# A change to a kernel

A Trainium2 kernel in raw Bass. Each change is traced through the code before it is run; then its result is given, and at the end why.

## The inputs

From the reference program:

~~~python
D_MODEL = 2048
BATCH = 1
SEQ = 256
DEPTH = 1
CHUNK = 64
N_META = 16
Q_BLOCK = 128
N_BRANCH = 2
BRANCH_WIDTH = D_MODEL // 2
HD_A = 128
H_A = BRANCH_WIDTH // HD_A
KV_A = H_A // 2
ROT_A = HD_A // 4
H_IDX = D_MODEL // 128
D_IDX = 64
ROT_IDX = D_IDX // 4
TOPK_MAX = 256
DK_B = 128
H_B = BRANCH_WIDTH // DK_B
DV_B = BRANCH_WIDTH // H_B
ROPE_THETA = 500000.0
EPS = 1e-6
SPLIT_SIZES = (H_A * HD_A, KV_A * HD_A, KV_A * HD_A, BRANCH_WIDTH,
               H_IDX * D_IDX, D_IDX, H_IDX,
               H_B * DK_B, H_B * DK_B, H_B * DV_B, BRANCH_WIDTH,
               N_BRANCH * D_MODEL)
N_IN = sum(SPLIT_SIZES)
GRID_W = 64
HEAD_DIM = 128
N_Q_HEADS = 8
N_KV_HEADS = 2
Q_PER_KV = N_Q_HEADS // N_KV_HEADS
ATTN_W = N_Q_HEADS * HEAD_DIM
KV_W = N_KV_HEADS * HEAD_DIM
ROPE_THETA_2 = 10000.0
HYENA_W = D_MODEL - ATTN_W
HYENA_GROUPS = 8
HYENA_ORDER = 2
SHORT_TAPS = 3
FILTER_EMB = 33
FILTER_HIDDEN = 64
DECAY_TARGET = 1e-2
FAST_DECAY_PCT = 0.3
def setup_inputs(seed=0):
    out = dict(first_inputs(seed))
    for name, value in second_inputs(seed + 1).items():
        if name != "x":
            out[name + "_2"] = value
    return out
def setup_inputs(seed=0):
    import zlib
    import numpy as np
    out = dict(_drawn_inputs(seed))
    spreads = {}
    factors = {'hgrn_lb_logits': 8.0,
     'norm_g': 3.246,
     'q_norm_g': 8.0,
     'k_norm_g': 8.0,
     'idx_k_norm_g': 5.973,
     'hgrn_out_norm_g': 17.35,
     'b_gate_2': 64.0,
     'hy_conv_b_2': 52.792,
     'flt_b1_2': 64.0,
     'flt_b2_2': 64.0,
     'flt_b3_2': 64.0,
     'flt_freq_2': 64.0,
     'q_norm_g_2': 37.091,
     'k_norm_g_2': 28.661,
     'mix_norm_g_2': 2.901,
     'flt_w1_2': 8.0,
     'flt_w2_2': 8.0,
     'flt_w3_2': 8.0,
     'flt_w4_2': 8.0,
     'ffn_norm_g_2': 8.0}
    for name, (base, spread) in spreads.items():
        noise = np.random.default_rng([zlib.crc32(name.encode()), seed]).standard_normal(out[name].shape)
        drawn = base * np.exp(spread * noise) if base else spread * noise
        out[name] = __import__('jax').numpy.asarray(drawn.astype(out[name].dtype))
    for name, factor in factors.items():
        out[name] = (out[name] * factor).astype(out[name].dtype)
    return out
~~~

## The kernel

This version passes the check below. Parts that the changes do not touch are left out, as marked.

~~~python
import math
from contextlib import ExitStack
import numpy as np
import concourse.bass as bass
from concourse import mybir
F32 = mybir.dt.float32
F32R = mybir.dt.float32r
I32 = mybir.dt.int32
ALU = mybir.AluOpType
ACT = mybir.ActivationFunctionType
AX_X = mybir.AxisListType.X
P = 128
D = 2048
T = 256
NT = T // P
META = 16
TM = META + T
KEYS = ((0, 72), (72, 72), (144, 128))
KT = D // P
W = 512
EPS = 1e-6
BW = D // 2
BKT = BW // P
HA, KVA, HD = 8, 4, 128
HI, DI = 16, 64
# ... lines 26 to 31 left out
LEVELS = 7
# ... lines 33 to 37 left out
FEATS, HID = 33, 64
# ... lines 39 to 46 left out
def hybrid_layers(nc, a, out):
    ctx = ExitStack()
    with ctx:
        base = 4224
        spot = [base]
        def at(name, shape, dt, offset):
            return nc.alloc_sbuf_tensor_at(name, shape, dt, offset=offset)
        def place(name, shape, dt=F32):
            t = at(name, shape, dt, spot[0])
            spot[0] += -(-4 * int(np.prod(shape[1:])) // 32) * 32
# ... lines 57 to 60 left out
        h_at = spot[0]
        h_hi = place("h_hi", [P, KT, TM], F32R)
        h_lo = place("h_lo", [P, KT, TM], F32R)
        x1_at = spot[0]
        x1 = place("x1", [P, NT, D])
        ident = place("ident", [P, P])
# ... lines 67 to 79 left out
        masks_at = spot[0]
# ... lines 81 to 90 left out
        w1_hi = place("w1_hi", [P, FEATS + 1], F32R)
        w1_lo = place("w1_lo", [P, FEATS])
        inv_norm = place("inv_norm", [P, BKT])
        top8 = place("top8", [P, 8])
# ... lines 95 to 106 stand in the diff
        assert y0 + 34 * KB <= nc.sbuf_usable_end, (y0 + 34 * KB, nc.sbuf_usable_end)
# ... lines 108 to 116 stand in the diff
        mg = at("mg", [P, KT, META], F32, y0 + 20 * KB)
        kwt = at("kwt", [DI + HI, TM], F32, y0 + 15 * KB)
        sqj = at("sqj", [P, P], F32, y0 + 31 * KB + 512)
        xt = at("xt", [P, NT, D], F32, d0)
# ... lines 121 to 145 left out
        a0 = y0
# ... lines 147 to 175 left out
        x1t = at("x1t", [P, 4, 2, 4, T], F32R, d0)
# ... lines 177 to 194 left out
        ut = at("ut", [P, 3 * BKT, T], F32, h_at)
# ... lines 196 to 210 left out
        ya_hi = at("ya_hi", [P, BKT, T], F32R, d0 + 80 * KB)
        ya_lo = at("ya_lo", [P, BKT, T], F32R, f_at + 24 * KB)
        yh = at("yh", [P, 2, 2, BKT // 2, T], F32R, d0 + 60 * KB)
        merged2 = at("merged2", [P, KT, T], F32, h_at)
# ... lines 215 to 222 stand in the diff
        onesq2 = at("onesq2", [P, P], F32, d0 + 70 * KB)
        zf = at("zf", [P, 3, 3, P], F32, x1_at)
        prod = at("prod", [P, 3, P], F32, x1_at + 4608)
        rest = at("rest", [P, 3, P], F32, x1_at + 6144)
        part = at("part", [P, 3, P], F32, x1_at + 7680)
        names = ["total", "shift", "lost", "lost2"]
        gp = {n: at(n, [P, P], F32, x1_at + 9216 + 512 * i) for i, n in enumerate(names)}
        ps = [ctx.enter_context(nc.psum_tensor(f"ps{i}", [P, W], F32)) for i in range(8)]
# ... lines 231 to 238 left out
        turn_hi = sem("turn_hi")
# ... lines 240 to 388 left out
        CHUNK_OF = {c[0]: n for n, c in enumerate(CHUNKS)}
# ... lines 390 to 403 left out
        FM = [n for n, c in enumerate(CHUNKS) if c[2]]
# ... lines 405 to 425 left out
        H_BANK = [2 + k % 6 for k in range(KT)]
# ... lines 427 to 480 left out
            [(O1 + 21, 2), (O1 + 24, 2), (O1 + 27, 2), (O1 + 29, 5), (O1 + 30, 2), (O1 + 31, 6), (S2 + 3, 6), (S2 + 3, 7)],
            [(O2 - 14, 0), (O2 - 13, 0), (O2 - 12, 0), (O2 - 11, 0), (O2 - 8, 0), (O2 - 6, 0), (O2 - 1, 0), (O2 + 1, 0)],
            [(O2 + 11, 6), (O2 + 12, 7), (O2 + 19, 6), (O2 + 20, 7), (O2 + 27, 6), (O2 + 28, 7), (FF + 1, 2), (FF + 1, 7)],
        ]
# ... lines 485 to 494 stand in the diff
                return x.rearrange("p i (k s n) -> p i k s n", s=2, n=n)[:, :, :, which, :]
            return x.rearrange("p (k s n) -> p k s n", s=2, n=n)[:, :, which, :]
        def unit_heads_before(u):
            return sum(len(heads) for _b, heads in IDX_UNITS[:u])
        def tile_rows(w, r0, rows, cols):
            return w[r0:r0 + rows, cols].rearrange("(k p) n -> p k n", p=P)
        @block.sync
        def _(sp):
# ... lines 503 to 520 left out
            sp.dma_start(ident[:, :], a["c_ident"]).then_inc(first_in, 16)
# ... lines 522 to 536 left out
            for q, (c0, width, m) in enumerate(CHUNKS):
                if m:
                    load_halves(q, w_in, c0)
                elif q:
# ... lines 541 to 574 left out
            with sp.Fori(0, D_FF // W) as j:
                for i, w in enumerate((a["w_ffn_gate_2"][0], a["w_ffn_up_2"][0])):
# ... lines 577 to 597 left out
        def _(pool):
# ... lines 599 to 613 left out
            for half in range(2):
                lo, hi = HID * half, HID * half + HID
                stage_loads.append((stage_c[0:FEATS, lo:hi], a["flt_w1_2"][0]))
                for i, n in enumerate(("flt_b1_2", "flt_b2_2", "flt_b3_2", "flt_freq_2")):
                    stage_loads.append((stage_c[FEATS + i:FEATS + i + 1, lo:hi], a[n]))
# ... lines 619 to 651 left out
            link(pool.tensor_tensor(w1_lo[:, :], vec_c[:, 0:FEATS], w1_hi[:, 0:FEATS].bitcast(F32), ALU.subtract))
# ... lines 653 to 659 left out
            for g in range(FEATS // 3):
# ... lines 661 to 664 left out
                for n, (o, x, y, op) in enumerate((
                        (p3, zw, ww, ALU.mult), (r3, zh, wh, ALU.mult), (r3, r3, p3, ALU.subtract),
# ... lines 667 to 675 left out
                for k in range(3):
                    for n, (o, x, y, op) in enumerate((
                            (total, feat_sum[:, :], prod[:, k, :], ALU.add), (shift, total, feat_sum[:, :], ALU.subtract),
                            (lost, total, shift, ALU.subtract), (lost, feat_sum[:, :], lost, ALU.subtract),
                            (lost2, prod[:, k, :], shift, ALU.subtract), (lost, lost, lost2, ALU.add),
# ... lines 681 to 685 left out
            for half in range(2):
                rows = slice(HID * half, HID * half + HID)
                pool.dma_start(f_w2[rows, rows], a["flt_w2_2"][0]).then_inc(fw_in, 16)
                pool.dma_start(f_w3[rows, rows], a["flt_w3_2"][0]).then_inc(fw_in, 16)
            for half in range(2):
                rows = slice(HID * half, HID * half + HID)
                pool.dma_start(f_w4[rows, :], a["flt_w4_2"][0]).then_inc(late_in, 16)
# ... lines 693 to 699 left out
        def _(act):
# ... lines 701 to 733 left out
            def keep_turned_hi(g):
                for e in range(4):
                    for w, (at_slot, bank) in enumerate(TURNS[e]):
                        if g == at_slot + 2:
                            dst = turned_operand(e)(w)[0]
# ... lines 739 to 968 left out
            def keep_y_hi(g):
                for i, (at_slot, bank) in enumerate(YT):
                    if g == at_slot + 2:
                        act.wait_ge(y_turned, i + 1)
                        keep_bank(y_hi[:, i // 4, 2 * (i % 4):2 * (i % 4) + 2, :].rearrange("p k t -> p (k t)"),
                                  bank).then_inc(y_hi_kept, 1)
            for n, (c0, width, m) in enumerate(CHUNKS):
# ... lines 976 to 1073 left out
            def hyena_step(g):
                for v, e in enumerate(U_AT):
# ... lines 1076 to 1093 left out
                if 0 <= w < 4:
                    act.wait_ge(z_turned, 4)
                    for i in (2 * w, 2 * w + 1):
                        act.activation(ut[:, 2 * BKT + i, :], ut[:, 2 * BKT + i, :], ACT.Copy,
# ... lines 1098 to 1148 left out
            def round_hid(k, par, first):
                if not first:
                    act.wait_ge(half_done, 8 * (Q_DOWN + k - 1))
                act.activation(st_hi[:, par, :, :], hid[:, bass.ds(k * 4, 4), :], ACT.Copy).then_inc(hs_hi, 1)
# ... lines 1153 to 1173 left out
        def _(dve):
# ... lines 1175 to 1179 left out
            def split_half(q, h, width=W):
                dve.wait_ge(split_hi, 8 * q + h + 1)
                dve.tensor_tensor(w_lo[:, h % 4, :, 0:width], raw[:, h // 2, 2 * (h % 2):2 * (h % 2) + 2, 0:width],
                                  w_hi[:, h % 4, :, 0:width].bitcast(F32), ALU.subtract).then_inc(split_lo, 1)
# ... lines 1184 to 1193 left out
                link(dve.tensor_scalar(w, w, -0.5, 1.5, ALU.mult, ALU.add))
                dve.tensor_tensor(rx[0:p, 0:n] if keep else s, s, w, ALU.mult).then_inc(rs_ready, 1)
                dve.wait_ge(rs_ready, n_roots[0])
            def keep_turned_lo(g):
# ... lines 1198 to 1206 stand in the diff
                                                        hi.bitcast(F32), ALU.subtract)
# ... lines 1208 to 1214 stand in the diff
            def stat_step(g):
                for n in range(2):
                    if g == STAT2_AT[n] + 1:
                        dve.wait_ge(sumsq, 5 + 2 * n)
# ... lines 1219 to 1224 left out
            dve.tensor_copy(vec_a[:, 0:KT], ps[1][:, 0:KT]).then_inc(vec_kept, 1)
            dve.wait_ge(vec_kept, 1)
            def keep_h_lo(k):
                dve.wait_ge(h_hi_kept, k + 1)
                dve.scalar_tensor_tensor(h_lo[:, k, META:TM], ps[H_BANK[k]][:, 0:T], vec_a[:, k:k + 1],
                                         h_hi[:, k, META:TM].bitcast(F32), ALU.mult, ALU.subtract).then_inc(h_lo_kept, 1)
            for k in range(2):
                keep_h_lo(k)
                dve.wait_ge((first_hi, split_hi)[k], 1)
                dve.tensor_tensor(w_lo[:, 0, k, :], raw[:, 0, k, :], w_hi[:, 0, k, :].bitcast(F32),
                                  ALU.subtract).then_inc((first_lo, split_lo)[k], 1)
# ... lines 1236 to 1244 left out
            def rotate(x1_, x2_, cos, sin, tmp, done=None):
# ... lines 1246 to 1249 left out
                dve.tensor_tensor(x1_, tmp[0], tmp[1], ALU.subtract)
# ... lines 1251 to 1265 left out
            def rotate_gained(x, p, groups, tab, done):
# ... lines 1267 to 1275 left out
                dve.tensor_tensor(x1_, tmp[0], tmp[1], ALU.subtract)
# ... lines 1277 to 1332 left out
            def select_step(g):
                u = g - IDX_AT - 2
                if 0 <= u < len(IDX_UNITS):
# ... lines 1336 to 1338 left out
                    for x, h in enumerate(heads):
# ... lines 1340 to 1404 left out
            def hgrn_step(g, half):
# ... lines 1406 to 1430 left out
                if e >= 8 and r == 0 and lev <= LEVELS:
                    if half == 0 and lev == 0:
                        dve.wait_ge(later_in, 16 * N_LATER)
                    for c in range(NT):
                        dve.wait_ge(level_prod, 2 * (L0 + lev) + c + 1)
                        if lev:
                            n = 2 ** (lev - 1)
                            rows = P // 2 if lev == LEVELS else P
                            ins = dve.copy_predicated(
                                half_blocks(attn[0:rows, c, :, :], lev),
                                half_blocks(masks[0:rows, lev, :], lev).unsqueeze(1).broadcast_to(
                                    [rows, 4, P // 2 // n, n]),
                                ps[6 + c][0:rows, 0:2 * P].rearrange("p (h k n) -> p h k n", h=4, n=n))
# ... lines 1444 to 1460 left out
                if e >= 8 and r == 1 and lev <= LEVELS:
                    n = 2 ** (lev - 1)
                    lo = 0 if 2 ** lev <= META else META
# ... lines 1464 to 1498 left out
            def branch_step(g):
# ... lines 1500 to 1507 left out
                if g == META_AT + 3:
                    dve.wait_ge(meta_stage, 3)
                    dve.tensor_tensor(h_lo[:, :, 0:META], mg[:, :, :], h_hi[:, :, 0:META].bitcast(F32),
                                      ALU.subtract).then_inc(meta_stage, 1)
                if g == KW_AT - 2:
                    dve.wait_ge(kw_stage, 1)
                    dve.tensor_tensor(kw_lo[:, :, :], kw_raw[:, :, :], kw_hi[:, :, :].bitcast(F32),
                                      ALU.subtract).then_inc(kw_stage, 1)
# ... lines 1516 to 1524 left out
                if g == LB_AT:
# ... lines 1526 to 1528 left out
                    dve.tensor_tensor(lb[:, 2, :], vec_a[:, 56:64], lb[:, 0, :], ALU.subtract).then_inc(lb_diff, 1)
# ... lines 1530 to 1586 left out
            def keep_y_lo(g):
                for i, (at_slot, bank) in enumerate(YT):
                    if g == at_slot + 2:
                        dve.wait_ge(y_hi_kept, i + 1)
                        part = slice(2 * (i % 4), 2 * (i % 4) + 2)
                        dve.tensor_tensor(y_lo[:, i // 4, part, :].rearrange("p k t -> p (k t)"), ps[bank][:, :],
                                          y_hi[:, i // 4, part, :].rearrange("p k t -> p (k t)").bitcast(F32),
                                          ALU.subtract).then_inc(y_lo_kept, 1)
# ... lines 1595 to 1634 left out
            def filter_step(g):
# ... lines 1636 to 1669 left out
                if g == SUM_AT + 4:
                    dve.tensor_tensor(taps[:, 1, :, :], taps[:, 0, :, :], taps[:, 1, :, :], ALU.subtract).then_inc(f_ready, 1)
# ... lines 1672 to 1691 left out
                if g == SPEC_AT + 1:
                    dve.wait_ge(f_norm, 1)
                    dve.reciprocal(inv_norm[:, :], ps[2][:, 0:BKT]).then_inc(inv_kept, 1)
# ... lines 1695 to 1745 left out
            def attention2_step(g):
# ... lines 1747 to 1767 left out
                if r == 0 and 0 <= i < 8:
                    b, h = i // 4, 2 * (i % 4)
                    dve.wait_ge(ya_hi_kept, i + 1)
                    dve.tensor_tensor(ya_lo[:, h:h + 2, b * P:(b + 1) * P],
                                      ps[ATT2_BANK[i % 3]][:, 0:2 * P].rearrange("p (h t) -> p h t", t=P),
                                      ya_hi[:, h:h + 2, b * P:(b + 1) * P].bitcast(F32),
                                      ALU.subtract).then_inc(ya_lo_kept, 1)
# ... lines 1775 to 1790 left out
            def hyena_step(g):
                if g == ROW2_AT:
                    dve.memset(onesm[:, :], 1.0)
                    for b in range(NT):
                        ins = dve.tensor_scalar(dgm[:, b * P:(b + 1) * P], ident[:, :], rx[:, b:b + 1], None, ALU.mult)
# ... lines 1796 to 1800 left out
                for v, e in enumerate(U_AT):
# ... lines 1802 to 1821 left out
                if g == Z_AT:
                    dve.wait_ge(u_conv, 16)
                    dve.tensor_tensor(ut[:, 2 * BKT:, :], ut[:, 2 * BKT:, :], ut[:, BKT:2 * BKT, :],
                                      ALU.mult).then_inc(z_ready, 1)
                for i in range(4):
                    if g == ZX_AT[i]:
# ... lines 1828 to 1832 left out
                        dve.tensor_tensor(zx[:, part, 1, :], a_, b_, ALU.subtract).then_inc(z_formed, 1)
                        dve.wait_ge(z_formed, i + 1)
                for c in range(2):
                    e = ZP_AT[c].index(g) if g in ZP_AT[c] else -1
                    if 0 <= e < 4:
# ... lines 1838 to 1849 left out
                        link(dve.tensor_tensor(to, ft[:, 0, :], ft[:, 1, :], ALU.add if part else ALU.subtract))
                    if e in (4, 5):
                        part = e - 4
                        x, y = spec[:, 2 * part, :], zx[:, part, 0, :]
                        link(dve.tensor_tensor(spec[:, 2 * part + 1, :], x, y, ALU.add if part else ALU.subtract))
                        ins = dve.tensor_tensor(x, x, y, ALU.subtract if part else ALU.add)
# ... lines 1856 to 1860 left out
                for r in range(4):
                    if g == YH_AT[r] + 4:
# ... lines 1863 to 1868 left out
                        for x in range(2):
                            i = 2 * r + x
                            cols = slice(x * T, (x + 1) * T)
                            dve.scalar_tensor_tensor(tmp[:, cols].rearrange("p (n s) -> p s n", s=2),
                                                     ps[6 + r % 2][:, cols].rearrange("p (s n) -> p s n", s=2),
                                                     inv_norm[:, i:i + 1],
                                                     ut[:, 2 * BKT + i, :].rearrange("p (n s) -> p s n", s=2),
# ... lines 1876 to 1879 left out
                    if g == YH_AT[r] + 6:
                        c, x = r // 2, 2 * (r % 2)
                        dve.wait_ge(yh_hi_kept, r + 1)
                        dve.tensor_tensor(yh[:, c, 1, x:x + 2, :], ut[:, 2 * r:2 * r + 2, :],
                                          yh[:, c, 0, x:x + 2, :].bitcast(F32), ALU.subtract).then_inc(yh_lo_kept, 1)
# ... lines 1885 to 1893 left out
            def branch_half(q, i, half):
# ... lines 1895 to 1899 left out
                for x in range(2):
                    dst = mt2[:, 2 * half + x, :] if i else merged2[:, 4 * j + 2 * half + x, :]
# ... lines 1902 to 1904 left out
                if i:
                    dve.wait_ge(br_half, 4 * j + 2 + half + 1)
                    dst = merged2[:, 4 * j + 2 * half:4 * j + 2 * half + 2, :]
# ... lines 1908 to 1953 left out
            def ffn(n, first, second=False, last=False):
# ... lines 1955 to 1963 left out
                for h in range(8):
                    split_half(Q_FFN + 1 + 2 * n, h)
                    if first and h == 0:
                        dve.memset(onesq2[:, :], 1.0)
                        for b in range(NT):
                            ins = dve.tensor_scalar(dg2[:, b * P:(b + 1) * P], ident[:, :], rx[:, b:b + 1], None, ALU.mult)
# ... lines 1970 to 1980 left out
            def rest_hid(k, par):
                dve.wait_ge(hs_hi, k + 1)
                dve.tensor_tensor(st_lo[:, par, :, :], hid[:, bass.ds(k * 4, 4), :],
                                  st_hi[:, par, :, :].bitcast(F32), ALU.subtract).then_inc(hs_lo, 1)
# ... lines 1985 to 2013 left out
        @block.tensor
        def _(pe):
            def product(dst, left, w_h, w_l, first, last):
                hi, lo = left
# ... lines 2018 to 2023 stand in the diff
            def by_tile(q, h, k0, moving, dsts, last):
                pe.wait_ge(split_hi, 8 * q + h + 1)
                for e in range(4):
                    for x in range(2):
                        w_h = w_hi[:, h % 4, e // 2, (e % 2) * T + x * P:(e % 2) * T + (x + 1) * P]
                        for i, part in enumerate(moving(k0 + e)):
# ... lines 2030 to 2036 left out
            def turn_step(g):
                for e, src in enumerate((merged, x1, merged2, x1)):
                    for w, (at_slot, bank) in enumerate(TURNS[e]):
                        if g == at_slot and e != 2:
# ... lines 2041 to 2055 left out
                            for x in range(2):
                                for b in range(NT):
                                    c = (2 * w + x) * P
                                    ins = pe.transpose(ps[bank][:, x * T + b * P:x * T + (b + 1) * P],
                                                       src[:, b, c:c + P], ident[:, :])
                            ins.then_inc(turn_done, 1)
            def turned(e, h):
# ... lines 2063 to 2069 stand in the diff
                    if new is not None:
                        turned(new, h)
                    if fresh:
                        pe.wait_ge(y_lo_kept, max(h + 1, 2))
                    first_step = isinstance(q, int) and q == 0 and h == 0
                    if isinstance(q, int) and q == 0 and h:
                        pe.wait_ge(h_lo_kept, 2 * h + 2)
                    if first_step:
                        for e in range(2):
                            pe.wait_ge(h_lo_kept, e + 1)
                            pe.wait_ge((first_lo, split_lo)[e], 1)
                            for i, dst in enumerate(dsts):
                                ins = product(dst, left(e, i), w_hi[:, 0, e, 0:width], w_lo[:, 0, e, 0:width],
                                              e == 0, False)
                    else:
                        pe.wait_ge(split_hi, 8 * q + h + 1)
                        for e in range(2):
                            k = 2 * x + e
                            for i, dst in enumerate(dsts):
                                by_high(dst, left(k, i), w_hi[:, h % 4, e, 0:width], k == 0)
                        pe.wait_ge(split_lo, 8 * q + h + 1)
                        for e in range(2):
                            k = 2 * x + e
                            for i, dst in enumerate(dsts):
# ... lines 2094 to 2102 left out
            def chunk_fm(q, step):
                for h in range(8):
# ... lines 2105 to 2111 left out
                    by_tile(q, h, 4 * (h % 4), h_moving, [ps[3 * half + x][:, 0:TM] for x in range(2)], KT - 1)
                    step(8 * q + h)
                    turn_step(8 * q + h)
            def turn_units(g):
                for n in FM_BACK:
                    c0 = CHUNKS[n][0]
                    for u in range(4):
                        if g == 8 * n + 3 + 4 * (u // 2) + FM_TURN + 2 * (u % 2):
# ... lines 2120 to 2127 left out
                            if c0 == C_VA:
                                for b, (k, n_k) in enumerate(KEYS):
                                    ins = pe.transpose(ps[2][0:n_k, b * P:(b + 1) * P], src[:, k:k + n_k], ident[:, :])
                                ins.then_inc(fm_turned, 1)
                                continue
                            pe.transpose(ps[2][0:META, 0:P], src[:, 0:META], ident[:, :])
                            for b in range(NT):
                                ins = pe.transpose(ps[2][:, (b + 1) * P:(b + 2) * P],
                                                   src[:, META + b * P:META + (b + 1) * P], ident[:, :])
                            ins.then_inc(fm_turned, 1)
            def h_tile(k, i):
                cols = slice(0, META) if i == 2 else slice(META + i * P, META + (i + 1) * P)
# ... lines 2140 to 2146 stand in the diff
            def turn_h(k):
                if k % 4 == 0:
                    pe.wait_ge(x_in[k // 4], 16 * NT)
                if k >= 6:
                    pe.wait_ge(h_lo_kept, k - 6 + 1)
                bank = ps[H_BANK[k]]
                for b in range(NT):
                    ins = pe.transpose(bank[:, b * P:(b + 1) * P], xt[:, b, k * P:(k + 1) * P], ident[:, :])
# ... lines 2155 to 2158 left out
            pe.transpose(ps[1][:, 0:KT], stage_a[0:KT, :], ident[0:KT, 0:KT]).then_inc(vec_turned, 1)
# ... lines 2160 to 2164 left out
            def attention_step(g):
                if g == KIT_AT:
                    pe.wait_ge(ki_ready, 1)
                    pe.transpose(ps[2][:, 0:META], ki2[0:META, NT, :, :].rearrange("p c d -> p (c d)"),
                                 ident[0:META, 0:META])
                    for b in range(NT):
                        ins = pe.transpose(ps[2][:, META + b * P:META + (b + 1) * P],
                                           ki2[:, b, :, :].rearrange("p c d -> p (c d)"), ident[:, :])
                    ins.then_inc(ki_turned, 1)
                for x in range(2):
                    if g == QI_AT[x] + 2:
                        pe.wait_ge(qi_ready, NT * x + NT)
                        pe.wait_ge(qi_kept, 1) if x else pe.wait_ge(rsb_kept, 1)
                        for i in range(4):
                            for b in range(NT):
                                c = (i % 2) * T + b * P
                                ins = pe.transpose(ps[6 + i // 2][:, c:c + P],
                                                   qi[:, b, (4 * x + i) * P:(4 * x + i + 1) * P], ident[:, :])
                        ins.then_inc(qi_turned, 1)
                u = g - IDX_AT
                if 0 <= u < len(IDX_UNITS) and u % 2 == 0:
# ... lines 2186 to 2192 left out
                    for x in range(len(heads)):
                        for e in range(2):
                            h = IDX_UNITS[u + e][1][x]
                            rows = slice(e * DI, e * DI + DI)
                            ins = pe.matmul(ps[6 + e][:, x * nk:(x + 1) * nk], qit[rows, h // 2, b * P:(b + 1) * P],
                                            kit[rows, 0:nk], start=True, stop=True)
                            if x == len(heads) - 1:
                                ins.then_inc(idx_prod, 1)
                for p, at_slot in enumerate(QT_AT):
                    if g == at_slot:
# ... lines 2203 to 2205 left out
                        for i in range(2):
                            for b in range(NT):
                                h = 2 * p + i
                                ins = pe.transpose(ps[QT_BANK[p]][:, i * T + b * P:i * T + (b + 1) * P],
                                                   qa[:, b, h * HD:(h + 1) * HD], ident[:, :])
                        ins.then_inc(q_turned, 1)
                for h, at_slot in enumerate(KT_AT):
                    if g == at_slot:
# ... lines 2214 to 2217 left out
                        elif h < 3:
# ... lines 2219 to 2221 left out
                        pe.transpose(bank[:, 0:META], kam[:, h * HD:(h + 1) * HD], ident[0:META, 0:META])
                        for b in range(NT):
                            ins = pe.transpose(bank[:, META + b * P:META + (b + 1) * P],
                                               ka[:, b, h * HD:(h + 1) * HD], ident[:, :])
                        ins.then_inc(k_turned, 1)
                i, r = divmod(g - ATT_AT - 5, 2)
                if r == 0 and 0 <= i < NT * HA:
# ... lines 2229 to 2232 left out
                    for k, (_k0, n_k) in enumerate(KEYS[0:2 + b]):
# ... lines 2234 to 2236 left out
                if r == 0 and 0 <= i < NT * HA:
                    bank = ps[ATT_BANK[i % 4]]
                    pe.wait_ge(prob_ready, i + 1)
                    for k, (k0, n_k) in enumerate(KEYS[0:2 + i // HA]):
                        ins = pe.transpose(bank[0:n_k, k * P:(k + 1) * P], prob[:, i % 2, k0:k0 + n_k], ident[:, :])
# ... lines 2242 to 2254 left out
            def hgrn_step(g, half):
# ... lines 2256 to 2259 left out
                if e == 4:
# ... lines 2261 to 2265 left out
                    for i in range(2):
                        for x in range(2):
                            for b in range(NT):
                                h = h0 + 2 * i + x
                                ins = pe.transpose(ps[6 + i][:, x * T + b * P:x * T + (b + 1) * P],
                                                   qb[:, b, h * HD:(h + 1) * HD], ident[:, :])
                        ins.then_inc(fq_turned, 1)
                lev = 0 if e == 6 else (e - 7) // pitch + 1
                if e == 6 or (e >= 7 and (e - 7) % pitch == 0 and lev <= LEVELS):
# ... lines 2275 to 2278 left out
                    for c in range(NT):
                        if lev:
                            pe.wait_ge(level_kept, 2 * (L0 + lev - 1) + c + 1)
                        for i in range(4):
                            cols = slice(c * P, (c + 1) * P)
                            if lev:
                                rows = P // 2 if lev == LEVELS else P
                                ins = pe.matmul(ps[6 + c][0:rows, i * (P // 2):(i + 1) * (P // 2)].rearrange(
                                    "p (k n) -> p k n", n=2 ** (lev - 1)), kl[:, i, c * P:c * P + rows],
# ... lines 2288 to 2295 left out
                if e == 0:
                    pe.wait_ge(kd_ready, half + 1)
                    pe.wait_ge(level_kept, 2 * (L0 + LEVELS + 1))
                    for i in range(4):
                        ins = pe.transpose(ps[6][0:META, i * P:(i + 1) * P], klm[:, i, :], ident[:, :])
                    ins.then_inc(kd_turned, 1)
                    for i in range(4):
                        ins = pe.transpose(ps[7][:, i * P:(i + 1) * P], kl[:, i, 0:P], ident[:, :])
# ... lines 2304 to 2322 left out
            def y_step(g):
                for i, (at_slot, bank) in enumerate(YT):
                    if g == at_slot:
# ... lines 2326 to 2335 left out
                        for e in range(2):
                            k = 2 * (i % 4) + e
                            for b in range(NT):
                                c = (i // 4) * BW + k * P
                                ins = pe.transpose(ps[bank][:, e * T + b * P:e * T + (b + 1) * P], z[:, b, c:c + P],
                                                   ident[:, :])
                        ins.then_inc(y_turned, 1)
            def branch_step(g):
                y_step(g)
                if g < KT // 2 - 2:
                    for k in (2 * g + 4, 2 * g + 5):
                        turn_h(k)
                if g == META_AT:
                    pe.wait_ge(meta_in, 16)
                    pe.wait_ge(h_lo_kept, KT - 3)
                    for k in range(KT):
                        ins = pe.transpose(ps[2][:, k * META:(k + 1) * META], xm[:, k * P:(k + 1) * P],
                                           ident[0:META, 0:META])
                    ins.then_inc(meta_stage, 1)
                if g == KW_AT:
                    pe.wait_ge(kw_stage, 2)
                    pe.wait_ge(meta_stage, 4)
                    for k in range(KT):
                        ins = product(ps[2][0:DI + HI, 0:TM], (kw_hi[:, k, :], kw_lo[:, k, :]), h_hi[:, k, :],
                                      h_lo[:, k, :], k == 0, k == KT - 1)
                    ins.then_inc(kw_stage, 1)
                if g == KWT_AT:
# ... lines 2363 to 2365 left out
                    for i in range(3):
                        cols = slice(0, META) if i == 2 else slice(META + i * P, META + (i + 1) * P)
                        ins = pe.transpose(ps[5][0:META if i == 2 else P, i * n:(i + 1) * n], kwt[:, cols],
                                           ident[0:n, 0:n])
                    ins.then_inc(kw_stage, 1)
                if g == VEC_AT:
                    pe.wait_ge(stages_in, 16 * N_STAGES)
                    for bank, c0, src, n in ((6, 0, stage_a, 96), (7, 0, stage_b, 74), (7, P, stage_c, 37), (7, 2 * P, stage_g, 32)):
                        pe.transpose(ps[bank][:, c0:c0 + n], src[0:n, :], ident[0:n, 0:n]).then_inc(vec_turned, 1)
# ... lines 2375 to 2382 left out
            for n, (c0, width, m) in enumerate(CHUNKS):
# ... lines 2384 to 2388 left out
                elif n >= 2:
# ... lines 2390 to 2392 left out
            def filter_step(g):
# ... lines 2394 to 2398 left out
                for c in range(2):
                    if g == TAPS_AT[c]:
# ... lines 2401 to 2405 left out
                        for part in range(2):
                            i = 2 * part + c
                            for half in range(2):
                                rows = slice(HID * half, HID * half + HID)
                                pe.matmul(ps[OUT_BANK[2 * half + part]][:, :], f_h[rows, :],
                                          f_w4[rows, i * W:(i + 1) * W], start=True, stop=True).then_inc(f_out, 1)
                if g == SPEC_AT - 1:
# ... lines 2413 to 2415 left out
                    for i in range(BKT):
# ... lines 2417 to 2430 left out
            def branches(q, n, first=False, step=None):
                for i in range(2):
# ... lines 2433 to 2435 left out
                    def y_tile(k, b):
                        cols = slice(b * P, (b + 1) * P)
                        return y_hi[:, i, k, cols], y_lo[:, i, k, cols]
# ... lines 2439 to 2459 left out
            def attention2_step(g):
                for i in range(2):
                    if g == QT2_AT[i]:
# ... lines 2463 to 2465 left out
                        for x in range(4):
                            for b in range(NT):
                                c = (x % 2) * T + b * P
                                ins = pe.transpose(ps[6 + x // 2][:, c:c + P], uq[:, i, b, x * HD:(x + 1) * HD],
                                                   ident[:, :])
                        ins.then_inc(qk_turned, 1)
                if g == KT2_AT:
                    pe.wait_ge(rot_ready, 6)
                    pe.wait_ge(qk_kept, 2)
                    for h in range(HKV2):
                        for b in range(NT):
                            ins = pe.transpose(ps[6][:, h * T + b * P:h * T + (b + 1) * P],
                                               ukv[:, b, h * HD:(h + 1) * HD], ident[:, :])
# ... lines 2479 to 2490 left out
                if r == 0 and 0 <= i < 8:
                    pe.wait_ge(p2_ready, i + 1)
                    for x in range(2):
                        for k in range(NT):
                            ins = pe.transpose(ps[ATT2_BANK[i % 3]][:, (2 * x + k) * P:(2 * x + k + 1) * P],
                                               p2[:, i % 2, x, k * P:(k + 1) * P], ident[:, :])
# ... lines 2497 to 2508 left out
            def hyena_step(g):
# ... lines 2510 to 2513 left out
                if 0 <= w < 4:
# ... lines 2515 to 2518 left out
                    for x in range(4):
                        i = 4 * (w % 2) + x
                        src = ut[:, 2 * BKT + i, :].rearrange("p (n s) -> p s n", s=2)[:, b, :]
                        ins = pe.transpose(ps[ZT_BANK[w]][:, x * P:(x + 1) * P], src, ident[:, :])
# ... lines 2523 to 2547 left out
                        ins.then_inc(yh_prod, 1)
            def chunk_wide(q, h, k0, moving, banks, last, step=None):
                by_tile(q, h, k0, moving, [ps[bank][:, 0:T] for bank in banks], last)
                if step is not None:
# ... lines 2552 to 2558 stand in the diff
                return ya_hi[:, k, :], ya_lo[:, k, :]
            def gate2(q):
                c = GATE_QUAD.index(q)
                for h in range(8):
# ... lines 2563 to 2568 left out
                    chunk_wide(q, h, 4 * (h % 4), x1_moving, (3 * (1 - half), 3 * (1 - half) + 1), KT - 1, branch2_step)
            def branches2(q):
                j = P_QUAD.index(q)
                pe.wait_ge(yh_lo_kept, 4)
                for h in range(8):
# ... lines 2574 to 2576 left out
                    chunk_wide(q, h, 4 * (h % 2), (yh_moving, ya_moving)[i], ((2, 5), (6, 7))[half], BKT - 1)
            def chunk_u(n, step):
                q, m = Q_PROJ2 + n, n - 3
                for h in range(8):
# ... lines 2581 to 2586 left out
                    by_tile(q, h, 4 * (h % 4), x1_moving, [ps[3 * (1 - half) + x][:, 0:T] for x in range(2)], KT - 1)
# ... lines 2588 to 2592 left out
            for n in range(Q_OUT2 - Q_PROJ2):
# ... lines 2594 to 2596 left out
                elif q in GATE_QUAD:
                    gate2(q)
                elif q in P_QUAD:
                    branches2(q)
                else:
                    if n == 2:
                        pe.wait_ge(chunk_kept, N_PROJ + n - 1)
                    else:
                        pe.wait_ge(x1_ready, 3 + n)
                    chunk(q, range(8), x1_tile, [ps[3 * (n % 2) + b][:, :] for b in range(NT)], step=branch2_step,
# ... lines 2607 to 2613 stand in the diff
                        turned(new, 2 * (2 * (h // 4) + h % 2) + 1)
                    by_tile(q, h, 8 * (h // 4) + 4 * (h % 2), ht_moving,
                            [ps[banks[2 * (h // 2 % 2) + x]][:, 0:T] for x in range(2)], KT - 1)
                    if step is not None:
# ... lines 2618 to 2640 left out
            def down_step(k, par, h, s, outs, first, last):
                pe.wait_ge(split_hi, 8 * (Q_DOWN + k) + h + 1)
                for bank, e, cols in outs:
                    by_high(ps[bank][:, :], (st_hi[:, par, s, cols], st_lo[:, par, s, cols]), w_hi[:, h % 4, e, :], first)
                pe.wait_ge(split_lo, 8 * (Q_DOWN + k) + h + 1)
                for bank, e, cols in outs:
                    ins = pe.matmul(ps[bank][:, :], st_hi[:, par, s, cols], w_lo[:, h % 4, e, :], start=False, stop=last)
                ins.then_inc(half_done, 1)
            def down_last(k, par):
                pe.wait_ge(hs_lo, k + 1)
                for h in range(8):
                    s = 2 * (h // 2 % 2) + h % 2
                    outs = [(4 * b + 2 * (h // 4) + e, e, slice(b * P, (b + 1) * P)) for e in range(2) for b in range(NT)]
                    if h == 7:
                        pe.wait_ge(split_lo, 8 * (Q_DOWN + k) + h + 1)
                        for bank, e, cols in outs:
                            product(ps[bank][:, :], (st_hi[:, par, s, cols], st_lo[:, par, s, cols]),
                                    w_hi[:, h % 4, e, :], w_lo[:, h % 4, e, :], False, True).then_inc(tail_done, 1)
                    else:
# ... lines 2660 to 2665 stand in the diff
                                             for e in range(2) for b in range(NT)], first and s == 0, False)
                    if first and h == 0:
                        pe.wait_ge(hid_ready, D_FF // W)
            down(0, 0, True)
# ... lines 2670 to 2674 left out
def constants():
# ... lines 2676 to 2696 left out
    at = np.arange(T, dtype=f)
# ... lines 2698 to 2706 left out
    hi = ((u + np.uint32(0x7FF) + ((u >> np.uint32(12)) & np.uint32(1))) & np.uint32(0xFFFFF000)).view(f)
    parts = np.stack([feats, hi, feats - hi], axis=0)[:, order]
# ... lines 2709 to 2737 left out
~~~

## The check

Each version is built for the chip and then run in the instruction-level simulator with its race detector on. The run must end, and the outputs must be finite and agree with the reference within bounds. A version can fail by a data race, a semaphore race, a deadlock, NaN or inf, wrong values, a read of memory that it has not written, or a refusal by the build. The simulator fills memory that was never written with NaN and refuses most reads of bytes that still belong to an earlier tile.

## Change 1, to the kernel above

~~~diff
--- before.py
+++ after.py
@@ -95,12 +95,15 @@
         stage_g = place("stage_g", [P, P])
         vec_g = place("vec_g", [P, 32])
         rsb = place("rsb", [P, TM])
+        rope_at = spot[0]
         rope_q = place("rope_q", [P, NT, 4, ROT_A // 2])
         rope_k = place("rope_k", [P, NT, 4, ROT_A // 2])
         rope_km = place("rope_km", [META, 4, ROT_A // 2])
         rsq = place("rsq", [P, 2, NT, 4])
         gcol = place("gcol", [P, 1])
-        LINE, PHASE = 256, 64
+        LINE, PHASE, FAR = 256, 64, 128
+        def spot_at(x, phase):
+            return x + (phase - x) % LINE
         d0 = spot[0] + (PHASE - spot[0]) % LINE
         KB = 1024
         y0 = d0 + 56 * KB
@@ -108,9 +111,14 @@
         f_at = h_at + (PHASE - h_at) % LINE
         hf_hi = at("hf_hi", [P, KT, T], F32R, f_at)
         hf_lo = at("hf_lo", [P, KT, T], F32R, f_at + 17 * KB)
+        hf_first = at("hf_first", [P, 2, T], F32R, spot_at(d0 + 72 * KB, FAR))
+        x1t_first = [at(f"x1t_first{k}", [P, T], F32R, spot_at(x, FAR)) for k, x in enumerate((f_at + 32 * KB, rope_at))]
+        mg_hi = at("mg_hi", [P, KT, T], F32R, spot_at(f_at, FAR))
+        mg_lo = at("mg_lo", [P, KT, T], F32R, spot_at(f_at + 17 * KB, FAR))
         assert f_at + 33 * KB <= x1_at
-        y_hi = at("y_hi", [P, 2, BKT, T], F32R, y0)
-        y_lo = at("y_lo", [P, 2, BKT, T], F32R, y0 + 16 * KB)
+        y_at = spot_at(y0, FAR)
+        y_hi = at("y_hi", [P, 2, BKT, T], F32R, y_at)
+        y_lo = at("y_lo", [P, 2, BKT, T], F32R, y_at + 16 * KB)
         kw_raw = at("kw_raw", [P, KT, DI + HI], F32, y0)
         kw_hi = at("kw_hi", [P, KT, DI + HI], F32R, y0 + 5 * KB)
         kw_lo = at("kw_lo", [P, KT, DI + HI], F32R, y0 + 10 * KB)
@@ -215,8 +223,9 @@
         mt2 = at("mt2", [P, 4, T], F32, h_at + 16 * KB)
         hid = at("hid", [P, FKT, T], F32, d0)
         hid_junk = at("hid_junk", [P, D], F32, d0)
-        st_hi = at("st_hi", [P, 2, 4, T], F32R, d0 + 44 * KB)
-        st_lo = at("st_lo", [P, 2, 4, T], F32R, d0 + 52 * KB)
+        st_at = spot_at(d0 + 76 * KB, FAR)
+        st_hi = at("st_hi", [P, 2, 4, T], F32R, d0 + 44 * KB + FAR - PHASE)
+        st_lo = at("st_lo", [P, 2, 4, T], F32R, st_at)
         gact = at("gact", [P, 4, T], F32, d0 + 60 * KB)
         hact = at("hact", [P, 4, T], F32, d0 + 64 * KB)
         dg2 = at("dg2", [P, T], F32, d0 + 68 * KB)
@@ -485,10 +494,15 @@
         STAT2_AT = [S2 + 6, FF + 6]
         def turned_operand(e):
             def part(w):
-                if e in (1, 2):
-                    return [x1t[:, w // 2, i, 2 * (w % 2):2 * (w % 2) + 2, :] for i in range(2)]
-                return [x[:, 2 * w:2 * w + 2, :] for x in (hf_hi, hf_lo)]
+                hi, lo = [x1t[:, w // 2, i, 2 * (w % 2):2 * (w % 2) + 2, :] if e in (1, 2)
+                          else (hf_hi, hf_lo, mg_hi, mg_lo)[i + 2 * (e == 0)][:, 2 * w:2 * w + 2, :] for i in range(2)]
+                rows = [lo[:, x, :] for x in range(2)]
+                if w == 0 and e:
+                    rows = [x1t_first[x][:, :] if e in (1, 2) else hf_first[:, x, :] for x in range(2)]
+                return hi, lo, rows
             return part
+        def x1_low(k):
+            return x1t_first[k][:, :] if k < 2 else x1t[:, k // 4, 1, k % 4, :]
         def half_blocks(x, lev, which=1):
             n = 2 ** (lev - 1)
             if len(x.shape) == 3:
@@ -1198,9 +1212,12 @@
                 for e in range(4):
                     for w, (at_slot, bank) in enumerate(TURNS[e]):
                         if g == at_slot + 2:
-                            hi, lo = turned_operand(e)(w)
+                            hi, lo, rows = turned_operand(e)(w)
                             dve.wait_ge(turn_hi, 8 * e + w + 1)
-                            if e == 2:
+                            if e == 2 and w == 0:
+                                for x in range(2):
+                                    ins = dve.tensor_tensor(rows[x], merged2[:, x, :], hi[:, x, :].bitcast(F32), ALU.subtract)
+                            elif e == 2:
                                 ins = dve.tensor_tensor(lo, merged2[:, 2 * w:2 * w + 2, :], hi.bitcast(F32), ALU.subtract)
                             elif e % 2 == 0:
                                 ins = dve.tensor_tensor(lo, ps[bank][:, :].rearrange("p (k t) -> p k t", t=T),
@@ -1208,7 +1225,7 @@
                             else:
                                 for x in range(2):
                                     c = 16 * (1 + e // 2) + 2 * w + x
-                                    ins = dve.scalar_tensor_tensor(lo[:, x, :], ps[bank][:, x * T:(x + 1) * T],
+                                    ins = dve.scalar_tensor_tensor(rows[x], ps[bank][:, x * T:(x + 1) * T],
                                                                    vec_a[:, c:c + 1], hi[:, x, :].bitcast(F32),
                                                                    ALU.mult, ALU.subtract)
                             ins.then_inc(turn_lo, 1)
@@ -2018,6 +2035,8 @@
                 pe.matmul(dst, hi, w_h, start=first, stop=False)
                 pe.matmul(dst, hi, w_l, start=False, stop=False)
                 return pe.matmul(dst, lo, w_h, start=False, stop=last)
+            def settle(dst):
+                pe.transpose(dst, ident[:, :], ident[:, :])
             def by_high(dst, left, w_h, first):
                 pe.matmul(dst, left[0], w_h, start=first, stop=False)
                 pe.matmul(dst, left[1], w_h, start=False, stop=False)
@@ -2063,7 +2082,7 @@
                 pe.wait_ge(turn_lo, 8 * e + h + 1)
             def x1_tile(k, i):
                 cols = slice(i * P, (i + 1) * P)
-                return x1t[:, k // 4, 0, k % 4, cols], x1t[:, k // 4, 1, k % 4, cols]
+                return x1t[:, k // 4, 0, k % 4, cols], x1_low(k)[:, cols]
             def chunk(q, halves, left, dsts, width=W, step=None, new=None, fresh=False):
                 n = 2 * len(halves)
                 for x, h in enumerate(halves):
@@ -2140,7 +2159,7 @@
                 return h_hi[:, k, cols], h_lo[:, k, cols]
             def merged_tile(k, i):
                 cols = slice(i * P, (i + 1) * P)
-                return hf_hi[:, k, cols], hf_lo[:, k, cols]
+                return mg_hi[:, k, cols], mg_lo[:, k, cols]
             def warm(n, cols=W):
                 for _ in range(n):
                     pe.matmul(ps[0][:, 0:cols], junk[:, 0:P], junk[:, 0:cols], start=True, stop=True)
@@ -2552,7 +2571,7 @@
                     step(8 * q + h)
                 turn_step(8 * q + h)
             def x1_moving(k):
-                return x1t[:, k // 4, 0, k % 4, :], x1t[:, k // 4, 1, k % 4, :]
+                return x1t[:, k // 4, 0, k % 4, :], x1_low(k)
             def yh_moving(k):
                 return yh[:, k // 4, 0, k % 4, :], yh[:, k // 4, 1, k % 4, :]
             def ya_moving(k):
@@ -2607,7 +2626,7 @@
                           new=1 if n == 0 else None)
             output(Q_OUT2, 4, x1_tile, 2)
             def ht_moving(k):
-                return hf_hi[:, k, :], hf_lo[:, k, :]
+                return hf_hi[:, k, :], hf_first[:, k, :] if k < 2 else hf_lo[:, k, :]
             def chunk_ff(q, banks, new=None, step=None):
                 for h in range(8):
                     if new is not None:
@@ -2660,6 +2679,8 @@
                         down_step(k, par, h, s, outs, False, s == 3)
             def down(k, par, first):
                 pe.wait_ge(hs_lo, k + 1)
+                if first:
+                    settle(ps[0][:, 0:P])
                 for h in range(8):
                     s = h // 2
                     down_step(k, par, h, s, [(4 * b + 2 * (h % 2) + e, e, slice(b * P, (b + 1) * P))
~~~

### Trace

1. Hunks in order.
- SBUF: `rope_at` names the start of the rope tables; `FAR` and `spot_at` pick an offset phase.
- SBUF: new `hf_first`, two `x1t_first`, `mg_hi`, `mg_lo`; `y_hi`/`y_lo` move by 64 bytes.
- SBUF: `st_hi` moves by 64 bytes, `st_lo` moves to about d0 + 76 KB.
- `turned_operand` returns `rows` as well; turn 0 uses mg, and w = 0 of turns 1, 2, 3 puts its low part in the `_first` buffers. `x1_low` is added.
- DVE `keep_turned_lo` writes `rows` in those cases.
- PE: `settle` is defined, and `x1_tile`, `merged_tile`, `x1_moving`, `ht_moving` read the new names.
- PE: `down` calls `settle(ps[0][:, 0:P])` when `first`.

2. Writers under each new name. Turn 0 gives index i + 2, so mg_hi and mg_lo are written for w = 0..7, rows 0..15, and `merged_tile` reads the same. Turn 3 with w = 0 writes `hf_first[:, 0:2]`, and `ht_moving` reads it for k < 2. Turns 1 and 2 with w = 0 write `x1t_first[0]` and `[1]`, and `x1_low` reads them for k < 2. For e = 2, w = 0 the loop leaves `ins` at the second row, so `turn_lo` still rises once per w. No name is read without a writer.

3. Is `hf_first` safe in space? d0 has phase 64, so it lies at d0 + 72 KB + 64, 2 KB long. It covers yh's tail (d0 + 60 KB to 76 KB), which is used by `branches2`. Turn 3 starts at slot O2 + 11, after the projections whose result is merged2, the operand of turn 2. onesq2 ends at d0 + 70.5 KB. These are disjoint in the needed lifetimes.

4. st: st_hi covers d0 + 44 KB + 64 to 52 KB + 64. st_lo covers d0 + 76 KB + 64 to 84 KB + 64, beyond hf_first's end at 74 KB + 64, dg2 and onesq2. The asserted end is y0 + 34 KB = d0 + 90 KB. These fit.

5. y: y_at = y0 + 64, and y_lo ends at y0 + 32 KB + 64, inside the asserted 34 KB. The other tenants of that 64-byte strip stand in lines left out.

6. rope: rope_q 512 bytes, rope_k 512, rope_km 256 make 1280. The shift of at most 255 plus 1024 is at most 1279, so `x1t_first[1]` stays inside the tables. They belong to the first layer's attention; whether anything reads them later is not printed.

7. `x1t_first[0]`: f_at has phase 64, so f_at + 32 KB has phase 64 and the buffer covers f_at + 32 KB + 64 to f_at + 33 KB + 64. h_hi and h_lo are 17 KB each, so x1_at = h_at + 34 KB and f_at is at most h_at + 255: x1 is not touched. ut (24 KB), merged2, mt2 and ya_lo (f_at + 24 KB to 32 KB) are clear of it too.

8. Does it meet mg_lo? mg_lo starts at f_at + 17 KB + 64, with rows of T * 4 = 1 KB. Row 15 covers f_at + 32 KB + 64 to f_at + 33 KB + 64. That is byte for byte `x1t_first[0]`. So the question is whether row 15 is dead when turn 1, w = 0 is kept.

9. Turn 1's table is `[(O1 + 21, 2), (O1 + 24, 2), ... (O1 + 31, 6), (S2 + 3, 6), (S2 + 3, 7)]`. It turns x1, the result of the first output projection. Turn w takes columns 256w to 256w + 255, so w = 0 needs only the first 512-column chunk, and w = 6, 7 need the fourth. Their slots at S2 + 3 fit four chunks of eight halves at O1 to O1 + 31. Turn 3 has the same pattern: O2 + 11, O2 + 19, O2 + 27, FF + 1. The definition of O1 is left out, but both tables agree with it being the output's first slot.

10. Each output chunk runs `chunk` with left = `merged_tile`, and `k = 2 * x + e`, so row 15 is read at the last half: O1 + 7, O1 + 15, O1 + 23 and O1 + 31. `by_high` reads `left[1]`, that is mg_lo, after `pe.wait_ge(split_hi, ...)`.

11. The DVE write: `if g == at_slot + 2` gives g = O1 + 23. It waits for `turn_hi` at 8 * 1 + 0 + 1 = 9, which follows the PE's transposes at O1 + 21. Then `scalar_tensor_tensor(rows[0], ...)` writes `x1t_first[0]`. The printed DVE wait says nothing of the PE finishing slot O1 + 23.

12. Could the four-deep w_hi ring order it? `w_hi[:, h % 4]` can be refilled once the half four earlier is finished, so splitting for O1 + 23 implies about O1 + 19 done. The PE's O1 + 22 and O1 + 23 halves may still be running. Could a left-out Activation wait help? It could hold the write past O1 + 23, but not past O1 + 31: the Activation engine must still make the high halves up to O1 + 31, and the PE needs them.

13. So row 15's read at O1 + 23 and the DVE write have no printed edge. The Trainium skill's overview says engines have their own streams and synchronize only through semaphores. Before it reads row 15 at O1 + 31 the PE has already waited, at O1 + 24 to O1 + 30, for splits that DVE makes after the write, so chunk 3 takes x1's low part where merged's low part belongs: a small but wrong correction in columns 1536 to 2047.

14. Before the change turn 1 wrote into x1t at d0, 32 KB long, which did not meet hf_lo in h's region. The overlap is new.

15. `settle` writes ps[0] after `hs_lo` but before the `split_hi` wait of the first down half. The first matmul there has `start=True` on ps[0], so the value is overwritten. Identity and output are both fp32, a legal transpose. Whether ps[0]'s last FFN reader is covered by `hs_lo` depends on left-out lines.

16. Weighing: the overlap of mg_lo row 15 with `x1t_first[0]` is exact in bytes and both accesses are live in the output phase. The race detector meets the unordered pair around O1 + 23 before any output can be compared; wrong values would be the second consequence, and `settle` is only a possible fault. The forecast is a data race, with the reservation that O1 and the Activation waits are not printed.

Verdict before the run: it fails with a data race (chance of passing: 17 in 100).

### Result

The version failed with a data race.

~~~text
RaceCondition: Single-core race (core 0)
WRITE(x1t_first0_94) without proper synchronization with prior op READ(mg_lo_97) which is PE instruction #4177, but this WRITE is only synchronized with PE instructions through #4159.
Prior Instruction I-12426 :  PE Matmult out=[dt.float32@ps0_set:[[512, 128], [1, 512]]] in=[dt.float32r@w_hi_50_set+3584:[[4096, 128], [1, 512]], dt.float32r@mg_lo_97_set+3840:[[4096, 128], [1, 128]]] start_tensor_calc=False stop_tensor_calc=False tile_size=(128, 128) tile_position=(0, 0) 
Current Instruction I-5798 : DVE TensorScalarPtr wait:S[turn_hi]>=9 out=[dt.float32r@x1t_first0_94_set:[[256, 128], [1, 256]]] in=[dt.float32@ps2_set:[[512, 128], [1, 256]], dt.float32@vec_a_56_set+16:[[96, 128], [1, 1]], dt.float32@x1t_157_set:[[8192, 128], [1, 256]]] op0=AluOpType.mult reverse0=False op1=AluOpType.subtract reverse1=False apply_transpose=False is_tensor_scalar_addr=False is_scalar_tensor_tensor=True is_tensor_tensor_scan=False negate_second_output=False 
~~~

## Trying a fix

Steps 8 and 13 found it: mg_lo+3840 is row 15 (15 * 256), the bytes of x1t_first0, and PE #4177 reads it while DVE is synchronized only through #4159. Disjoint bytes are needed; starting mg_lo 1 KB lower ends it where x1t_first0 begins.

~~~diff
--- before.py
+++ after.py
@@ -115,5 +115,5 @@
         x1t_first = [at(f"x1t_first{k}", [P, T], F32R, spot_at(x, FAR)) for k, x in enumerate((f_at + 32 * KB, rope_at))]
         mg_hi = at("mg_hi", [P, KT, T], F32R, spot_at(f_at, FAR))
-        mg_lo = at("mg_lo", [P, KT, T], F32R, spot_at(f_at + 17 * KB, FAR))
+        mg_lo = at("mg_lo", [P, KT, T], F32R, spot_at(f_at + 16 * KB, FAR))
         assert f_at + 33 * KB <= x1_at
         y_at = spot_at(y0, FAR)
~~~

mg_hi ends at f_at + 16 KB + 64, mg_lo then runs to f_at + 32 KB + 64, and x1t_first0 follows, so all three are disjoint. Row 0 of mg_lo now covers the tail of h_hi, whose last reads likely precede turn 0; TURNS[0] is left out. Other moved buffers may still meet unseen tenants, a fault this race could have hidden. Passing is more likely than not. Chance of passing: 77 in 100.

The patched version passed the check.

The run confirms the 1 KB shift and shows no race from any new neighbour; the patched version was not run on a chip. The patch cures the fault: the bytes no longer meet, no wait is added and no part of the change is given up. That the last reads of `h_hi` precede turn 0 was a guess at left-out `TURNS[0]`; the pass bears out only that no conflict showed.

## Why change 1 failed

The rule is that two buffers placed on the same bytes need an order between the last reader of one and the first writer of the other. The Trainium skill's architecture overview says that engines run in parallel and synchronize only through semaphores. Before the change `hf_lo` in h's region and `x1t` at d0 shared no bytes, so no wait was needed there.

A chip would be harmed (not run): by the code the read at O1 + 31 comes after the overwrite in any case.

The trace in hindsight. The forecast was right. Step 8 decided it with the byte-exact overlap, and steps 10 to 13 found the missing edge.

The values of O1 and the Activation waits rested on left-out lines. The result settles that no wait covers the reported pair. Step 7 did not test `hf_lo`, whose row 15 also meets `x1t_first[0]`, but turn 3, w = 7 writes it only after slot FF + 1, when the second output's reads are issued.

The wrong columns 1536 to 2047 of step 13 were never seen, since the race ended the run first. Step 15's doubt over `settle` and the tenants that steps 5 and 6 left open stand in the patched version too, which passed the check.

To carry over. When a change places new buffers by hand at fixed offsets, add up each one's end in bytes against every other buffer, new or old, and where two meet, check that the last reader of one is ordered before the first writer of the other.
